# A change to a kernel

A Trainium2 kernel in raw Bass for eight cores. Each change is traced through the code before it is run; then its result is given, and at the end why.

## The inputs

From the reference program:

~~~python
D_MODEL = 1024
BATCH = 8
SEQ = 4096
DEPTH = 1
N_HEADS = 8
HEAD_DIM = 64
D_ATTN = N_HEADS * HEAD_DIM
BLOCK = 256
TOPK = 3
Q_CHUNK = 32
NUM_BUCKETS = 32
MAX_DISTANCE = 128
D_RNN = D_MODEL
RNN_BLOCKS = 16
RNN_BLOCK_DIM = D_RNN // RNN_BLOCKS
CONV_WIDTH = 4
LRU_C = 8.0
D_FF = 4 * D_MODEL
EPS = 1e-6
IN_SPLITS = (D_ATTN, D_ATTN, D_ATTN, D_RNN, D_RNN, D_MODEL, D_MODEL)
D_IN = sum(IN_SPLITS)
kernel_name = "hybrid_moba_rglru_gated_block"
def setup_inputs(seed: int = 0) -> dict:
    key = jax.random.key(seed)
    ks = jax.random.split(key, 20)
    L, D = DEPTH, D_MODEL
    nrm = lambda k, shape, s: jax.random.normal(k, shape, jnp.float32) * s
    u = jax.random.uniform(ks[13], (L, D_RNN), jnp.float32, minval=0.9, maxval=0.999)
    sa = u ** (1.0 / LRU_C)
    lam = jnp.log(sa) - jnp.log1p(-sa)
    return {
        "x": nrm(ks[0], (BATCH, SEQ, D), 1.0),
        "norm1_w": 1.0 + nrm(ks[1], (L, D), 0.02),
        "w_in": nrm(ks[2], (L, D, D_IN), D ** -0.5),
        "b_gate": nrm(ks[3], (L, 2, D), 0.1),
        "q_norm_w": 1.0 + nrm(ks[4], (L, HEAD_DIM), 0.02),
        "k_norm_w": 1.0 + nrm(ks[5], (L, HEAD_DIM), 0.02),
        "rel_bias": nrm(ks[6], (NUM_BUCKETS, N_HEADS), 0.2),
        "conv_w": nrm(ks[7], (L, CONV_WIDTH, D_RNN), CONV_WIDTH ** -0.5),
        "conv_b": nrm(ks[8], (L, D_RNN), 0.02),
        "w_rg_a": nrm(ks[9], (L, RNN_BLOCKS, RNN_BLOCK_DIM, RNN_BLOCK_DIM), RNN_BLOCK_DIM ** -0.5),
        "b_rg_a": nrm(ks[10], (L, D_RNN), 0.1),
        "w_rg_i": nrm(ks[11], (L, RNN_BLOCKS, RNN_BLOCK_DIM, RNN_BLOCK_DIM), RNN_BLOCK_DIM ** -0.5),
        "b_rg_i": nrm(ks[12], (L, D_RNN), 0.1),
        "lru_lambda": lam,
        "w_proj_attn": nrm(ks[14], (L, D_ATTN, D), D_ATTN ** -0.5),
        "w_proj_rnn": nrm(ks[15], (L, D_RNN, D), D_RNN ** -0.5),
        "w_out": nrm(ks[16], (L, D, D), D ** -0.5),
        "norm2_w": 1.0 + nrm(ks[17], (L, D), 0.02),
        "w_ff1": nrm(ks[18], (L, D, D_FF), D ** -0.5),
        "w_ff2": nrm(ks[19], (L, D_FF, D), D_FF ** -0.5),
    }
~~~

## The kernel

This version passes the check below. Parts that the changes do not touch are left out, as marked.

~~~python
import math
import heapq
import contextlib
import numpy as np
import ml_dtypes
import concourse.bass as bass
import concourse.mybir as mybir
from concourse.bass_utils import run_bass_kernel_spmd
F32 = mybir.dt.float32
BF16 = mybir.dt.bfloat16
AF = mybir.ActivationFunctionType
ALU = mybir.AluOpType
AX = mybir.AxisListType
S, D, NH, DH = 4096, 1024, 8, 64
DFF = 4096
NT, CH, NCH, TPC = 32, 512, 8, 4
NB = 16
EPS = 1e-6
NEG = -30000.0
NCORES = 8
class Op:
    __slots__ = ("eng", "fn", "reads", "writes", "dsem", "cost", "lat", "nbytes", "fam", "prio", "nowaw", "tag", "extra", "rate")
class Prog:
    ENGS = ("sync", "scalar", "vector", "gpsimd", "tensor")
    HOP = 120.0
    HOPT = 350.0
    CALM = (60000.0, 330000.0)
    SLACK = 6000.0
    SHARE = {"sync": 0.25, "gpsimd": 0.75}
    FAMS = {"exp": (0,), "tanh": (0, 1), "gelu": (1,), "sqrt": (2,), "ln": (3,), "expln": (3,)}
    def __init__(self):
        self.ops = []
        self.regions = {}
        self.serial = 0
        self.bias = 0.0
        self.latest = {}
    def region(self, name, lo, hi):
        self.serial += 1
        self.regions[name] = (lo, hi, self.serial)
    def add(self, eng, fn, reads=(), writes=(), dsem=None, cost=100.0, lat=0.0, nbytes=0, fam=None, nowaw=False, tag="", extra=(), rate=320.0):
        o = Op()
        o.rate = rate
        o.extra = extra
        o.eng, o.fn, o.reads, o.writes, o.dsem = eng, fn, tuple(reads), tuple(writes), dsem
        o.cost, o.lat, o.nbytes, o.fam, o.nowaw, o.tag = cost, lat, nbytes, fam, nowaw, tag
        o.prio = len(self.ops) + self.bias
        self.ops.append(o)
        for k in o.writes:
            self.latest[k] = len(self.ops) - 1
        return len(self.ops) - 1
    def after(self, *keys):
        return tuple(self.latest[k] for k in keys)
# ... lines 53 to 205 left out
    WGAP = 700.0
# ... lines 207 to 248 left out
    def emit(self, nc, final_keys, filler=None):
# ... lines 250 to 256 left out
        def skip(j, i):
            return ops[j].eng == "tensor" and ops[i].eng == "tensor"
# ... lines 259 to 313 left out
        sems = {s: stack.enter_context(nc.semaphore(s.replace(":", "_"))) for s in names}
# ... lines 315 to 318 left out
        def run(ename, h):
            for i in order[ename]:
                for s, v in waits[i]:
                    h.wait_ge(sems[s], v)
                ins = ops[i].fn(h)
                if sig[i] is not None:
                    ins.then_inc(sems[sig[i][0]], 16 if ops[i].dsem is not None else 1)
            if ename == "sync":
                for s, v in fw.items():
                    h.wait_ge(sems[s], v)
# ... lines 329 to 331 left out
                def _(e):
                    run("sync", e)
                @block.scalar
                def _(e):
                    run("scalar", e)
                @block.vector
                def _(e):
                    run("vector", e)
                @block.gpsimd
                def _(e):
                    run("gpsimd", e)
                @block.tensor
                def _(e):
                    run("tensor", e)
def _t5_bucket(n):
    n = np.maximum(n, 0)
    nf = np.maximum(n, 1).astype(np.float32)
    large = 16 + (np.log(nf / np.float32(16)) / np.float32(math.log(8.0)) * np.float32(16)).astype(np.int32)
    large = np.minimum(large, 31)
    return np.where(n < 16, n, large)
def _host_consts():
    c = {}
    c["c_identb"] = np.eye(128, dtype=np.float32).astype(ml_dtypes.bfloat16)
    G = np.zeros((33, 384), np.float32)
# ... lines 356 to 370 left out
def build_nc():
    nc = bass.Bass("TRN2", target_bir_lowering=False)
    def dt_in(name, shape, dt=F32):
        return nc.dram_tensor(name, list(shape), dt, kind="ExternalInput").ap()
    def scr(name, shape, dt):
        return nc.dram_tensor(name, list(shape), dt, kind="Internal").ap()
# ... lines 377 to 394 left out
    outT_d = nc.dram_tensor("outT", [D, S], F32, kind="ExternalOutput").ap()
    scr_w = scr("scr_w", [NH, 384], BF16)
    bt_s = scr("bt_s", [128, NH * 256], BF16)
    VW = 260
# ... lines 399 to 408 left out
    P = Prog()
    root = contextlib.ExitStack()
    st = [root]
    cur = [0]
    peak = [0]
    def fsize(ap):
        n_ = 1
        for d_ in ap.shape[1:]:
            n_ *= d_
        return n_
    def alloc(name, shape, dtype):
        h = st[-1].enter_context(nc.sbuf_tensor("s_" + name, [128] + list(shape), dtype, align_bytes=64))
        esz = 4 if dtype == F32 else 2
        n_ = esz
        for s_ in shape:
            n_ *= s_
        lo = (cur[0] + 63) // 64 * 64
        cur[0] = lo + n_
        peak[0] = max(peak[0], cur[0])
        P.region(name, lo, lo + n_)
        full = (slice(None),) * (len(shape) + 1)
        return h[full]
    with root:
        banks = [root.enter_context(nc.psum_tensor("bank%d" % i, [128, 512], F32)) for i in range(8)]
        bankf = [b[:, :] for b in banks]
        bankb = [b[:, :].bitcast(BF16) for b in banks]
        def op(eng, meth, reads, writes, tag="", cost=None, **kw):
            lat = 0.0
            fam = None
            if eng == "tensor":
                nmov = fsize(kw["rhs"]) if "rhs" in kw else 128
                c_ = max(nmov / 2.4 + 2.6, 28.0)
                if "rhs" in kw and kw["rhs"].dtype == F32:
                    c_ *= 4
                lat = 170.0
            else:
                ref = kw.get("out", kw.get("ap", kw.get("in_")))
                nel = fsize(ref)
                src = kw.get("in_", kw.get("in0", None))
                ps = any(r[0] == "B" and len(r) == 2 for r in reads)
                if eng == "scalar":
                    nel = max(nel, fsize(src))
                    c_ = (nel + (172 if ps else 224)) / 1.2 + 10.0
                    for p_ in ("scale", "bias"):
                        if p_ in kw and not isinstance(kw[p_], (int, float)):
                            c_ += 90.0
                    lat = 90.0
                elif eng == "vector":
                    if meth == "tensor_reduce":
                        nel = fsize(src)
                    r_ = 1.0
                    if meth in ("tensor_copy", "tensor_scalar", "memset"):
                        if src is not None and src.dtype == BF16 and ref.dtype == BF16:
                            r_ = 0.5
                        elif not ps:
                            r_ = 0.5
                    if meth == "tensor_tensor_scan":
                        r_ = 2.1
                    if meth == "reciprocal":
                        r_ = 6.0
                    c_ = nel * r_ / 0.96 + (150.0 if ps else 130.0)
                    if meth == "scalar_tensor_tensor":
                        c_ += 50.0
                else:
                    c_ = nel * (1.8 if meth == "tensor_tensor" else 1.4) + 150.0
                    if kw.get("op", None) == ALU.pow:
                        c_ = nel * 170.0 + 400.0
                if eng == "scalar" and "func" in kw:
                    fam = {AF.Exp: "exp", AF.Tanh: "tanh", AF.Ln: "ln", AF.Sqrt: "sqrt", AF.Gelu_apprx_tanh: "gelu"}.get(kw["func"])
                    fam = kw.pop("fam", fam)
            if cost is not None:
                c_ = cost
            return P.add(eng, lambda e, m=meth, kw=kw: getattr(e, m)(**kw), reads, writes, cost=c_, lat=lat, fam=fam, tag=tag or (writes[0] if writes else ""))
        def dma(q, out, in_, dsem, reads, writes, nowaw=False, extra=(), rate=320.0):
            esz = 4 if in_.dtype == F32 else 2
            nb = esz * in_.shape[0] * fsize(in_)
            return P.add(q, lambda e: e.dma_start(out=out, in_=in_), reads, writes, dsem=dsem,
                         cost=(1000.0 if q == "gpsimd" else 350.0), nbytes=nb, nowaw=nowaw, tag="dma:" + dsem, extra=extra, rate=(280.0 if q == "gpsimd" else rate))
        identb = alloc("identb", [128], BF16)
        pvec = alloc("pvec", [8, 11], F32)
        nwc = alloc("nwc", [8], F32)
# ... lines 490 to 496 left out
        onesf = alloc("onesf", [128], F32)
        BT = alloc("BT", [NH, 256], BF16)
# ... lines 499 to 501 left out
        st.pop().close()
        cur[0] = base2
        st.append(contextlib.ExitStack())
        wx = [alloc("wx%d" % p, [8, 256], BF16) for p in range(4)]
# ... lines 506 to 509 left out
        NR = 4
        xr = [alloc("xr%d" % i, [CH + 3], F32) for i in range(8)]
        endX = cur[0]
        st.append(contextlib.ExitStack())
        qc0 = alloc("qc0", [NH, CH], BF16)
        kc0 = alloc("kc0", [4, CH], BF16)
        vst2 = alloc("vst2", [NH, VW], BF16)
        vc0 = alloc("vc0", [NH, VW], BF16)
        NPA = 4
        PTa = [alloc("PTa%d" % i, [CH], BF16) for i in range(NPA)]
        otma = alloc("otma", [4, 512], BF16)
        oTa = alloc("oTa", [4, CH], BF16)
        rcpa = alloc("rcpa", [4], F32)
        tabx = alloc("tabx", [NH], F32)
        Gs = alloc("Gs", [384], F32)
        wrow = alloc("wrow", [384], BF16)
        Js = alloc("Js", [128], BF16)
        hk2 = alloc("hk2", [NH, 256], BF16)
        hTe = [alloc("hTe%d" % i, [8, 128], BF16) for i in range(2)]
        endA0 = cur[0]
        st.pop().close()
        cur[0] = endX
        RNAMES = (("cv", CH, F32), ("cvb", CH, BF16), ("rr", CH, F32), ("ii", CH, F32), ("aa", CH, F32), ("gq", CH, F32))
        cv, cvb, rr, ii, aa, gq = [[alloc("%s%d" % (nm, i), [n_], d_) for i in range(NR)] for nm, n_, d_ in RNAMES]
        endR = cur[0]
        assert endA0 <= endR
        NHB = 3
        hTb = [None] * 3
        for i in range(2):
            hTb[i] = alloc("hTb%d" % i, [TPC, 8, 128], BF16)
        NORN = 16
        baseB = baseO = cur[0]
        st.append(contextlib.ExitStack())
        wqkv = [alloc("wqkv%d" % j, [8, 512], BF16) for j in range(3)]
        NXS, NHT = 4, 6
        xs = [alloc("xs%d" % i, [D], F32) for i in range(NXS)]
        hb = [alloc("hb%d" % i, [D], BF16) for i in range(2)]
        junk = alloc("junk", [D], BF16)
        nw = alloc("nw", [D], F32)
        sq = [alloc("sq%d" % i, [512], F32) for i in range(2)]
# ... lines 550 to 552 left out
        kst = [alloc("kstr%d" % i, [4, 256], BF16) for i in range(2)]
        vst = alloc("vst", [NH, VW], BF16)
        stat = alloc("stat", [4], F32)
        mhalf = alloc("mhalf", [16], F32)
# ... lines 557 to 559 left out
        hT = [alloc("hT%d" % i, [8, 128], BF16) for i in range(NHT)]
        pA_peak = cur[0]
        orn, wga, wgr, wpr = [], [], [], []
        tok_tiles = x_d.rearrange("(n p) d -> n p d", p=128)
        def load_x(t, extra=()):
            dma("sync", xs[t % NXS], tok_tiles[t], "x%d" % (t % NXS), [], ["xs%d" % (t % NXS)], extra=extra)
        NE = 8
        kmeans = []
        def hslot(t):
            i = t if t < NE else (t - NE) % NHT
            return (hT[i], "hT%d" % i) if i < NHT else (hTe[i - NHT], "hTe%d" % (i - NHT))
# ... lines 571 to 574 left out
        WORD = (2, 0, 1)
        def load_w(j):
            for i in range(2):
                g = (2 * j + i) % 4
                dma("sync", stg[g], wqkv_d[WORD[j]].rearrange("p (a b) -> p a b", a=8)[:, 4 * i:4 * i + 4, :], "stg%d" % g, [], ["stg%d" % g])
        def cast_w(j):
            for i in range(2):
                g = (2 * j + i) % 4
                w_ = WORD[j]
                op(("gpsimd" if j else "vector", "scalar")[i], ("tensor_copy", "copy")[i], ["stg%d" % g], ["wqkv%d:%d" % (w_, i)], out=wqkv[w_][:, 4 * i:4 * i + 4, :], in_=stg[g])
# ... lines 585 to 599 left out
        def bias_table(late):
            op("vector", "memset", [], ["tabx"], ap=tabx[32:33, :], constant=NEG)
            dma("sync", tabx[0:32, :], relb_d, "c1a", [], ["tabx"], extra=late)
            dma("sync", Gs[0:33, :], cG_d, "c1b", [], ["Gs"], extra=late)
            dma("sync", Js, cJ_d, "c1c", [], ["Js"], extra=late)
        def bias_table1():
            b = tbank()
            op("tensor", "matmul", ["tabx", "Gs"], ["B%d" % b], out=bankf[b][0:8, 0:384], lhsT=tabx[0:33, :], rhs=Gs[0:33, :], start=True, stop=True)
            op("vector", "tensor_copy", ["B%d" % b], ["wrow"], out=wrow[0:8, :], in_=bankf[b][0:8, 0:384])
            dma("sync", scr_w, wrow[0:8, :], "c2", ["wrow"], ["scr_w"])
            dma("sync", hk2, bass.AP(scr_w.tensor, 0, [[1, 128], [384, NH], [1, 256]]), "c3", ["scr_w"], ["hk2"])
        def bias_table2(g):
            b = rbank()
            op("tensor", "matmul", ["hk2", "Js"], ["B%d" % b], out=bankf[b], lhsT=Js, rhs=hk2[:, 2 * g:2 * g + 2, :].rearrange("p a b -> p (a b)"), start=True, stop=True)
            op("vector", "tensor_copy", ["B%d" % b], ["BT"], out=BT[:, 2 * g:2 * g + 2, :], in_=bankf[b].rearrange("p (a b) -> p a b", a=2, b=256))
        def ring(banks_):
            box = [0]
            def take():
                b = banks_[box[0] % len(banks_)]
                box[0] += 1
                return b
            return take
# ... lines 622 to 652 left out
        def HST(t):
            h_, hk = hslot(t)
            dma("sync", h_s[t], h_, "st_" + hk, [hk], ["h_s%d" % t], extra=P.after("wqkv0:1") if t < NE else ())
        def FEmm(t, j):
            h_, hk = hslot(t)
            b = ebank() if t < NE else abank0()
            for dt_ in range(8):
                op("tensor", "matmul", [hk, "wqkv%d:%d" % (j, dt_ // 4)], ["B%d" % b], tag="qkv", out=bankf[b], lhsT=h_[:, dt_, :],
                   rhs=wqkv[j][:, dt_, :], start=(dt_ == 0), stop=(dt_ == 7))
            return b
        def FEv(t):
            c, tl = t // TPC, t % TPC
            v_, vk = (vc0, "vc0") if c == 0 else ((vst2, "vst2"), (vst, "vst"))[c % 2]
            b = FEmm(t, 2)
            op("scalar", "copy", ["B%d" % b], [vk], out=v_[:, :, 0:260].rearrange("p h (t e) -> p h t e", t=4)[:, :, tl, 0:64],
               in_=bankf[b].rearrange("p (a b) -> p a b", a=8, b=64))
            if tl == TPC - 1:
                dma("sync", v_s[:, :, c], v_, vk, [vk], ["v_s%d" % c], rate=200.0)
# ... lines 671 to 712 left out
                def kmean():
                    op("vector", "tensor_reduce", kks, ["kms"], out=kms, in_=k_, axis=AX.X, op=ALU.add)
                    for h2 in range(2):
                        op("vector", "tensor_scalar", ["kms"], ["kmBD:%d" % nb_], out=kmBD[h2 * 64:(h2 + 1) * 64, :, h2, nb_], in0=kms[h2 * 64:(h2 + 1) * 64, :],
                           scalar1=1.0 / 256, scalar2=None, op0=ALU.mult)
# ... lines 718 to 721 left out
        def attention0():
            units = []
            n = [0]
            def unit(h, kt):
                def f():
                    hp = h // 2
                    q0 = kt * 128
                    nq = CH - q0
                    nb_ = min(256, nq)
                    pi = n[0] % NPA
                    n[0] += 1
                    op("tensor", "matmul", ["kc0:%d" % kt] + ["qc0:%d" % i for i in range(kt, 4)], ["B6"], tag="S0", out=bankf[6][:, 0:nq],
                       lhsT=kc0[:, hp, q0:q0 + 128], rhs=qc0[:, h, q0:CH], start=True, stop=True)
                    op("vector", "tensor_tensor", ["B6", "BT"], ["B6"], tag="bias0", out=bankf[6][:, 0:nb_], in0=bankf[6][:, 0:nb_], in1=BT[:, h, 0:nb_], op=ALU.add)
                    op("scalar", "activation", ["B6"], ["PTa%d" % pi], out=PTa[pi][:, 0:nq], in_=bankf[6][:, 0:nq], func=AF.Exp, fam="expln")
                    for qt in range(kt, 4):
                        op("tensor", "matmul", ["PTa%d" % pi, "vc0"], ["B5"], tag="AV0", out=bankf[5][:, qt * 65:(qt + 1) * 65],
                           lhsT=PTa[pi][:, (qt - kt) * 128:(qt - kt + 1) * 128], rhs=vc0[:, h, kt * 65:(kt + 1) * 65], start=(kt == 0 and qt == 0),
                           stop=(kt == 3), skip_group_check=True)
                    if kt == 3:
                        o4 = bankf[5][:, 0:260].rearrange("p (a b) -> p a b", a=4, b=65)
                        op("vector", "reciprocal", ["B5"], ["rcpa"], out=rcpa, in_=o4[:, :, 64])
                        op("vector", "tensor_tensor", ["B5", "rcpa"], ["otma:%d" % h], out=otma[:, :, h * 64:(h + 1) * 64], in0=o4[:, :, 0:64],
                           in1=rcpa.unsqueeze(2).to_broadcast([128, 4, 64]), op=ALU.mult)
                return f
            def fin(qt):
                def f():
                    b = 5 + qt % 2
                    for g in range(4):
                        op("tensor", "transpose", ["otma:%d" % h for h in range(NH)] + ["identb"], ["B%d" % b], tag="oT0", out=bankb[b][:, g * 128:(g + 1) * 128],
                           in_=otma[:, qt, g * 128:(g + 1) * 128], identity=identb)
                    op("vector", "tensor_copy", ["B%d" % b], ["oTa:%d" % qt], out=oTa[:, :, qt * 128:(qt + 1) * 128],
                       in_=bankb[b][:, 0:512].rearrange("p (a b) -> p a b", a=4, b=128))
                    if qt == 3:
                        dma("sync", oT_s, oTa, "oTa", ["oTa:%d" % i for i in range(4)], ["oT_s"])
                return f
            return [unit(h, kt) for h in range(NH) for kt in range(4)] + [fin(qt) for qt in range(4)]
        wB = []
        for p in range(4):
# ... lines 761 to 765 left out
        def HLOAD(c):
            i = c % NHB
            dma("sync", hTb[i], h_s.rearrange("t p a b -> p t a b")[:, c * TPC:(c + 1) * TPC], "hTb%d" % i, ["h_s%d" % t for t in range(c * TPC, (c + 1) * TPC)], ["hTb%d" % i])
        def RNN(c, cts, bank):
            hk = ["hTb%d" % (c % NHB)]
            h_ = hTb[c % NHB]
            for ct in cts:
                r = ct % NR
                p = ct // 2
                o_ = (ct % 2) * 128
                bx, by = bank(), bank()
                for b, w_, wk in ((bx, wx[p], "wx%d" % p), (by, wy[p], "wy%d" % p)):
                    for dt_ in range(8):
                        op("tensor", "matmul", hk + [wk], ["B%d" % b], tag="xy", out=bankf[b], lhsT=w_[:, dt_, o_:o_ + 128], rhs=h_[:, :, dt_, :],
                           start=(dt_ == 0), stop=(dt_ == 7))
                if c == 0:
                    op("vector", "memset", [], ["xr%d:h" % ct], ap=xr[ct][:, 0:3], constant=0.0)
                else:
                    op("vector", "tensor_copy", ["xr%d:m" % ct], ["xr%d:h" % ct], out=xr[ct][:, 0:3], in_=xr[ct][:, CH:CH + 3])
                op("scalar", "copy", ["B%d" % bx], ["xr%d:m" % ct], out=xr[ct][:, 3:CH + 3], in_=bankf[bx])
                op("scalar", "activation", ["B%d" % bx, "pvec"], ["cv%d" % r], out=cv[r], in_=bankf[bx], func=AF.Identity, scale=pvec[:, ct, 3:4],
                   bias=pvec[:, ct, 4:5])
                op("scalar", "activation", ["B%d" % by], ["gq%d" % r], out=gq[r], in_=bankf[by], func=AF.Gelu_apprx_tanh)
                for j in range(3):
                    op("vector", "scalar_tensor_tensor", ["xr%d:m" % ct, "xr%d:h" % ct, "pvec", "cv%d" % r], ["cv%d" % r], out=cv[r], in0=xr[ct][:, j:j + CH],
                       scalar=pvec[:, ct, j:j + 1], in1=cv[r], op0=ALU.mult, op1=ALU.add)
                op("gpsimd", "tensor_copy", ["cv%d" % r], ["cvb%d" % r], out=cvb[r], in_=cv[r])
        def RNN2(c, g, bank):
            cts = range(NR * g, NR * g + NR)
            for ct in cts:
                r = ct % NR
                ba, bi = bank(), bank()
                op("tensor", "matmul", ["cvb%d" % r, "wbda"], ["B%d" % ba], tag="ai", out=bankf[ba], lhsT=wbda[:, ct, :], rhs=cvb[r], start=True, stop=True)
                op("tensor", "matmul", ["cvb%d" % r, "wbdi"], ["B%d" % bi], tag="ai", out=bankf[bi], lhsT=wbdi[:, ct, :], rhs=cvb[r], start=True, stop=True)
                op("scalar", "activation", ["B%d" % ba, "hbias"], ["rr%d" % r], out=rr[r], in_=bankf[ba], func=AF.Tanh, scale=0.5, bias=hbias[:, ct, 0:1])
                op("scalar", "activation", ["B%d" % bi, "hbias"], ["ii%d" % r], out=ii[r], in_=bankf[bi], func=AF.Tanh, scale=0.5, bias=hbias[:, ct, 1:2])
            for ct in cts:
                r = ct % NR
                op("scalar", "activation", ["rr%d" % r, "nsp"], ["aa%d" % r], out=aa[r], in_=rr[r], func=AF.Exp, scale=nsp[:, ct:ct + 1], bias=nsp[:, ct:ct + 1])
                op("vector", "tensor_scalar", ["aa%d" % r], ["aa%d" % r], out=aa[r], in0=aa[r], scalar1=1.0, scalar2=None, op0=ALU.min)
                op("gpsimd", "tensor_tensor", ["aa%d" % r], ["rr%d" % r], out=rr[r], in0=aa[r], in1=aa[r], op=ALU.mult)
            for ct in cts:
                r = ct % NR
                op("scalar", "activation", ["rr%d" % r], ["rr%d" % r], out=rr[r], in_=rr[r], func=AF.Sqrt, scale=-0.25, bias=0.25)
            for ct in cts:
                r = ct % NR
                op("vector", "scalar_tensor_tensor", ["ii%d" % r, "rr%d" % r], ["ii%d" % r], out=ii[r], in0=ii[r], scalar=1.0, in1=rr[r], op0=ALU.add, op1=ALU.mult)
                op("vector", "tensor_tensor", ["ii%d" % r, "cv%d" % r], ["cv%d" % r], out=cv[r], in0=ii[r], in1=cv[r], op=ALU.mult)
                op("vector", "tensor_tensor_scan", ["aa%d" % r, "cv%d" % r, "hstate", "hstate:%d" % ct], ["ii%d" % r], out=ii[r], data0=aa[r], data1=cv[r],
                   initial=hstate[:, ct:ct + 1], op0=ALU.mult, op1=ALU.add)
                op("vector", "tensor_copy", ["ii%d" % r], ["hstate:%d" % ct], out=hstate[:, ct:ct + 1], in_=ii[r][:, CH - 1:CH])
        def RNN3(c, g):
            for ct in range(NR * g, NR * g + NR):
                r = ct % NR
                so = (c * 8 + ct) % NORN
                op("gpsimd", "tensor_tensor", ["ii%d" % r, "gq%d" % r], ["orn%d" % so], out=orn[so], in0=ii[r], in1=gq[r], op=ALU.mult)
        for t in range(4):
            FEn(t)
# ... lines 824 to 887 left out
        cur[0] = baseB
        st.append(contextlib.ExitStack())
        orn += [alloc("orn%d" % i, [CH], BF16) for i in range(8)]
        baseC = cur[0]
# ... lines 892 to 894 left out
        def gatew(p):
            wgr[p] = alloc("wgr%d" % p, [8, 256], BF16)
            wpr[p] = alloc("wpr%d" % p, [8, 256], BF16)
# ... lines 898 to 906 left out
        cur[0] = baseD
# ... lines 908 to 919 left out
        dbank = ring([0, 1, 2, 3, 4, 5, 6, 7])
        def GA(c, m, bank):
            h_ = hTb[c % NHB]
            p, o_ = m // 2, (m % 2) * 128
# ... lines 924 to 936 left out
            dma("sync", t1_s[c, m], ta, tk, [tk], ["t1_s%d_%d" % (c, m)])
        def GR(c, m, bank):
            h_ = hTb[c % NHB]
            p, o_ = m // 2, (m % 2) * 128
            s = m % 2
            sos = [(c * 8 + i) % NORN for i in range(8)]
            b = bank()
            for dt_ in range(8):
                op("tensor", "matmul", ["hTb%d" % (c % NHB), "wgr%d" % p], ["B%d" % b], tag="gate", out=bankf[b], lhsT=wgr[p][:, dt_, o_:o_ + 128], rhs=h_[:, :, dt_, :],
                   start=(dt_ == 0), stop=(dt_ == 7))
            ta, tk = (t2[s], "t2_%d" % s) if c < NCH - 1 else t6[m % 6]
            op("scalar", "activation", ["B%d" % b, "hbias"], [tk], out=ta, in_=bankf[b], func=AF.Tanh, scale=0.5, bias=hbias[:, m, 3:4])
            b = bank()
            for kt in range(8):
                op("tensor", "matmul", ["orn%d" % sos[kt], "wpr%d" % p], ["B%d" % b], tag="pr", out=bankf[b], lhsT=wpr[p][:, kt, o_:o_ + 128],
                   rhs=orn[sos[kt]], start=(kt == 0), stop=(kt == 7))
            op("vector", "scalar_tensor_tensor", ["B%d" % b, tk], [tk], out=ta, in0=ta, scalar=1.0, in1=bankf[b], op0=ALU.add, op1=ALU.mult)
            if c == 0:
                dma("sync", t1x[s], t1_s[0, m], "t1x%d" % s, ["t1_s0_%d" % m], ["t1x%d" % s])
                op("gpsimd", "tensor_tensor", ["t2_%d" % s, "t1x%d" % s], ["mst%d" % s], out=mst[s], in0=t2[s], in1=t1x[s], op=ALU.add)
                dma("sync", mT_s[:, m, :], mst[s], "mst%d" % s, ["mst%d" % s], ["mT_s%d" % m])
                return
            dma("sync", rm_s[c, m], ta, tk, [tk], ["rm_s%d_%d" % (c, m)])
        wslab = [0]
        def WCAST(key):
            if wslab[0] < 16:
                i = wslab[0]
                dma("gpsimd", wff_s[i], wff_d[i], "wc%d" % (i % 4), [], ["wff_s%d" % i, "wcq%d" % (i % 4)], extra=P.after(key))
                wslab[0] += 1
        def WPS(p):
            dma("gpsimd", wps[p], wpa_d.rearrange("p (k n) -> p k n", k=4)[:, :, p * 256:(p + 1) * 256], "wps%d" % p, [], ["wps%d" % p])
        dma("sync", oTb, oT_s, "oTb", ["oT_s"], ["oTb"])
        for p in range(4):
            dma("gpsimd", wga[p], wr_d[2, p].rearrange("p (a b) -> p a b", a=8), "wga%d" % p, [], ["wga%d" % p])
            WPS(p)
        def WGR(p, key):
            dma("gpsimd", wgr[p], wr_d[3, p].rearrange("p (a b) -> p a b", a=8), "wgr%d" % p, [], ["wgr%d" % p], extra=P.after(key))
            dma("gpsimd", wpr[p], wpr_d[p].rearrange("p (a b) -> p a b", a=8), "wpr%d" % p, [], ["wpr%d" % p], extra=P.after(key))
        def stageB(s, g, between=None):
            if s + g > 0:
                RNN(s, range(NR * g, NR * g + NR), dbank)
            if g == 0 and 0 < s < NCH - 1:
                HLOAD(s + 1)
            for half in range(2):
                for m in range(4 * g + 2 * half, 4 * g + 2 * half + 2):
                    GA(s, m, dbank)
                    if s > 0:
                        GR(s - 1, m, dbank)
                if half == 0:
                    if between is not None:
                        between()
                    if s + g > 0:
                        RNN2(s, g, dbank)
                    RNN3(s, g)
            if s == 0:
                for p in (2 * g, 2 * g + 1):
                    WGR(p, "orn%d" % (4 * g + 3))
            if s == 1:
                if g == 0:
                    dma("gpsimd", wpo_s[:, 0:4 * D], wpa_d, "wc0", [], ["wpo_s0", "wcq0"], extra=P.after("orn8"))
                else:
                    dma("gpsimd", wpo_s[:, 4 * D:12 * D], wo_d, "wc1", [], ["wpo_s1", "wcq1"], extra=P.after("orn12"))
            elif s > 1:
                for _ in range(2):
                    WCAST("orn%d" % ((s * 8 + 4 * g) % NORN))
        for s in range(NCH):
            for g in range(2):
                if (s, g) != (NCH - 1, 1):
                    stageB(s, g)
        st.pop().close()
        st.pop().close()
        cur[0] = base2
        st.append(contextlib.ExitStack())
        wo = alloc("wo", [8, D], BF16)
        mT = alloc("mT", [8, CH], BF16)
        kTr = [alloc("kTr0", [S], BF16)]
        sqt = [alloc("sqt%d" % i, [CH], F32) for i in range(2)]
        alloc("gap", [16], F32)
        NX1 = 12
        x1T = [alloc("x1T%d" % i, [CH], F32) for i in range(8)]
        rcp = alloc("rcp", [4], F32)
        assert cur[0] <= endX, (cur[0], endX)
        qp = [alloc("qp%d" % i, [4, CH], BF16) for i in (1, 0)][::-1]
        kTr.append(alloc("kTr1", [S], BF16))
        Vr = [alloc("Vr%d" % i, [2 * NCH * VW], BF16) for i in range(2)]
        otm = alloc("otm", [4, 512], BF16)
        gm = alloc("gm", [NH, 16], F32)
        top8 = alloc("top8", [NH, 8], F32)
        sel = [alloc("sel%d" % i, [TPC, NH, 16], F32) for i in range(2)]
        accO = alloc("acc", [2, 4, 65], F32)
        tmpo = alloc("tmpo", [4, 65], F32)
        assert cur[0] <= endR, (cur[0], endR)
        NPT = 8
        PT = [alloc("PT%d" % i, [CH], BF16) for i in range(4)]
        ss = alloc("ss", [CH], F32)
        rs2 = alloc("rs2", [CH], F32)
        assert cur[0] <= endR + 8192, (cur[0], endR)
        wpa = alloc("wpa", [4, D], BF16)
        alloc("gap2", [(endR + 16384 - cur[0]) // 2], BF16)
        PT += [alloc("PT%d" % i, [CH], BF16) for i in (4, 5)]
        oT = [None, alloc("oT1", [4, CH], BF16)]
        NRL = 2
        rl = [alloc("rl0", [CH], F32)]
        assert cur[0] == baseC, (cur[0], baseC)
        h2T = alloc("h2T", [8, CH], BF16)
        NW = 4
        wsl2 = alloc("wsl2", [4096], BF16)
        wsl = [alloc("wsl%d" % i, [4096], BF16) for i in range(2)] + [wsl2]
        uT = alloc("uT", [16, CH], BF16)
        wsl.append(alloc("wsl3", [4096], BF16))
        x1T += [alloc("x1T%d" % i, [CH], F32) for i in range(8, NX1)]
        oT[0] = alloc("oT0", [4, CH], BF16)
        t1r = [alloc("t1r%d" % i, [CH], F32) for i in range(2)]
        rmr = [alloc("rmr%d" % i, [CH], F32) for i in range(2)]
        rl.append(alloc("rl1", [CH], F32))
        PT += [alloc("PT%d" % i, [CH], BF16) for i in (6, 7)]
        p2_peak = cur[0]
        SB = [0, 1, 2, 3]
        OB = 4
        DB = [5, 6, 7]
        gctr, pctr, hctr = [0], [0], [0]
        def gbank():
            b = DB[gctr[0] % 3]
            gctr[0] += 1
            return b
        def QLOAD(c):
            dma("sync", qp[c % 2], q_s[c], "qp%d" % (c % 2), ["q_s%d_0" % c, "q_s%d_1" % c], ["qp%d" % (c % 2)])
        def GM(c, tl):
            s = c % 2
            b = (c * TPC + tl) // 2
            bk = OB
            for hp in range(4):
                op("tensor", "matmul", ["qp%d" % s] + ["kmBD:%d" % i for i in range(b)] + ["kmBD"], ["B%d" % bk], tag="gm", out=bankf[bk][:, hp * 32:(hp + 1) * 32],
                   lhsT=qp[s][:, hp, tl * 128:(tl + 1) * 128], rhs=kmBD[:, hp, :, :].rearrange("p a b -> p (a b)"), start=True, stop=True)
            op("vector", "tensor_tensor", ["B%d" % bk, "mtab"], ["gm"], out=gm, in0=bankf[bk][:, 0:128].rearrange("p (a b) -> p a b", a=8, b=16),
               in1=mtab[:, b, :].unsqueeze(1).to_broadcast([128, 8, 16]), op=ALU.add)
            for h in range(NH):
                op("vector", "max", ["gm"], ["top8:%d" % h], cost=150.0, out=top8[:, h, :], in_=gm[:, h, :])
            op("vector", "tensor_tensor", ["gm"] + ["top8:%d" % h for h in range(NH)], ["sel%d:%d" % (s, tl)], out=sel[s][:, tl], in0=gm,
               in1=top8[:, :, 2:3].to_broadcast([128, 8, 16]), op=ALU.is_ge)
        kvuse = [[], []]
        def KVLOAD(c, p):
# ... lines 1079 to 1090 left out
        def PACK(c):
            return {1: 4, 2: 2, 3: 2}.get(c, 1)
        def attention(c):
# ... lines 1094 to 1100 left out
                def scores(ks, tiles):
                    def f(e):
                        for kt, j in tiles:
                            q0 = max(0, kt - 4 * c) * 128
                            for h2 in range(2):
                                ins = e.matmul(out=bankf[SB[2 * j + h2]][:, 0:CH - q0], lhsT=kTr[ks][h2 * 64:(h2 + 1) * 64, (pi_ * (4 * c + 4) + kt) * 128:(pi_ * (4 * c + 4) + kt + 1) * 128],
                                               rhs=qp[s][h2 * 64:(h2 + 1) * 64, p, q0:CH], start=True, stop=True)
                        return ins
                    return f
# ... lines 1110 to 1189 left out
            def fin(qt):
                def f():
                    bk = OB
                    for g in range(4):
                        op("tensor", "transpose", ["otm:%d" % h for h in range(NH)] + ["identb"], ["B%d" % bk], tag="oT", out=bankb[bk][:, g * 128:(g + 1) * 128],
                           in_=otm[:, qt, g * 128:(g + 1) * 128], identity=identb)
                    op("vector", "tensor_copy", ["B%d" % bk], ["oT%d:%d" % (s, qt)], out=oT[s][:, :, qt * 128:(qt + 1) * 128],
                       in_=bankb[bk][:, 0:512].rearrange("p (a b) -> p a b", a=4, b=128))
                return f
# ... lines 1199 to 1202 left out
        def WLOAD():
            i = wctr[0]
            if i >= NCH * 16:
                return
            wctr[0] += 1
            s = i % NW
            dma("sync", wsl[s], wff_s[i % 16], "wsl%d" % s, ["wff_s%d" % (i % 16)], ["wsl%d" % s])
        def gating(c):
            s = c % 2
            def unit(m):
                def f():
                    r = m % 2
                    ta, tk, ra, rk = t1r[r], "t1r%d" % r, rmr[r], "rmr%d" % r
                    dma("sync", ta, t1_s[c, m], tk, ["t1_s%d_%d" % (c, m)], [tk])
                    dma("sync", ra, rm_s[c, m], rk, ["rm_s%d_%d" % (c, m)], [rk])
                    b = gbank()
                    for kt in range(4):
                        op("tensor", "matmul", ["oT%d:%d" % (s, i) for i in range(4)] + ["wpa"], ["B%d" % b], tag="pa", out=bankf[b], lhsT=wpa[:, kt, m * 128:(m + 1) * 128],
                           rhs=oT[s][:, kt, :], start=(kt == 0), stop=(kt == 3))
                    op("vector", "scalar_tensor_tensor", ["B%d" % b, tk], [tk], out=ta, in0=ta, scalar=1.0, in1=bankf[b], op0=ALU.add, op1=ALU.mult)
                    op("gpsimd" if m % 2 == 0 else "vector", "tensor_tensor", [tk, rk], ["mT:%d" % m], out=mT[:, m, :], in0=ta, in1=ra, op=ALU.add)
                return f
            return [(870.0, unit(m)) for m in range(8)]
        def outproj(c):
            def unit(dt_):
                def f():
                    xi = (c * 8 + dt_) % NX1
                    xk = "x1T%d" % xi
                    dma("sync", x1T[xi], xT_d[dt_ * 128:(dt_ + 1) * 128, c * CH:(c + 1) * CH], "xl%d" % xi, [], [xk])
                    b = gbank()
                    for kt in range(8):
                        op("tensor", "matmul", ["mT:%d" % i for i in range(8)] + ["wo:0", "wo:1"], ["B%d" % b], tag="op", out=bankf[b], lhsT=wo[:, kt, dt_ * 128:(dt_ + 1) * 128],
                           rhs=mT[:, kt, :], start=(kt == 0), stop=(kt == 7))
                    op("vector", "scalar_tensor_tensor", ["B%d" % b, xk], [xk], out=x1T[xi], in0=bankf[b], scalar=0.5, in1=x1T[xi], op0=ALU.mult, op1=ALU.add)
                    if dt_ == 0:
                        op("scalar", "activation", [xk], ["ss"], out=ss, in_=x1T[xi], func=AF.Square, scale=D ** -0.5)
                    else:
                        q_ = dt_ % 2
                        op("scalar", "activation", [xk], ["sqt%d" % q_], out=sqt[q_], in_=x1T[xi], func=AF.Square, scale=D ** -0.5)
                        op("vector" if dt_ == 7 else "gpsimd", "tensor_tensor", ["sqt%d" % q_, "ss"], ["ss"], out=ss, in0=ss, in1=sqt[q_], op=ALU.add)
                    if dt_ == 7:
                        b2 = gbank()
                        op("tensor", "matmul", ["ss", "onesf"], ["B%d" % b2], tag="nrm", out=bankf[b2], lhsT=onesf, rhs=ss, start=True, stop=True)
                        op("scalar", "activation", ["B%d" % b2], ["rs2"], out=rs2, in_=bankf[b2], func=AF.Ln, bias=EPS)
                        op("scalar", "activation", ["rs2"], ["rs2"], out=rs2, in_=rs2, func=AF.Exp, scale=-0.5, fam="expln")
                        for d2 in range(8):
                            xj = (c * 8 + d2) % NX1
                            op("vector", "scalar_tensor_tensor", ["x1T%d" % xj, "rs2", "nwc"], ["h2T:%d" % d2], out=h2T[:, d2, :], in0=x1T[xj], scalar=nwc[:, d2:d2 + 1],
                               in1=rs2, op0=ALU.mult, op1=ALU.mult)
                return f
            return [(1750.0, unit(dt_)) for dt_ in range(8)]
        wuse = [0]
        rctr = [0]
        def W1(c, half):
            def unit(f_):
                def f():
                    if f_ % 4 == 0:
                        WLOAD()
                    s = wuse[0] % NW
                    if f_ % 4 == 3:
                        wuse[0] += 1
                    w_ = wsl[s].rearrange("p (a b) -> p a b", a=8)
                    b = gbank()
                    r = rctr[0] % NRL
                    rctr[0] += 1
                    for dt_ in range(8):
                        op("tensor", "matmul", ["h2T:%d" % dt_, "wsl%d" % s], ["B%d" % b], tag="W1", out=bankf[b], lhsT=w_[:, dt_, (f_ % 4) * 128:(f_ % 4 + 1) * 128],
                           rhs=h2T[:, dt_, :], start=(dt_ == 0), stop=(dt_ == 7))
                    op("scalar", "activation", ["B%d" % b], ["rl%d" % r], out=rl[r], in_=bankf[b], func=AF.Relu)
                    op("gpsimd" if f_ % 3 == 2 else "vector", "tensor_tensor", ["rl%d" % r], ["uT:%d" % f_], out=uT[:, f_, :], in0=rl[r], in1=rl[r], op=ALU.mult)
                return f
            return [(1730.0, unit(f_)) for f_ in range(16)]
        def W2(c, half):
            def unit(dt_):
                def f():
                    if dt_ % 2 == 0:
                        WLOAD()
                    s = wuse[0] % NW
                    if dt_ % 2 == 1:
                        wuse[0] += 1
                    w_ = wsl[s].rearrange("p (a b c) -> p a b c", a=2, b=16)
                    xi = (c * 8 + dt_) % NX1
                    xk = "x1T%d" % xi
                    b = gbank()
                    for f_ in range(16):
                        op("tensor", "matmul", ["uT:%d" % f_, "wsl%d" % s], ["B%d" % b], tag="W2", out=bankf[b], lhsT=w_[:, dt_ % 2, f_, :],
                           rhs=uT[:, f_, :], start=(f_ == 0), stop=(f_ == 15))
                    op("vector", "tensor_tensor", ["B%d" % b, xk], [xk], out=x1T[xi], in0=bankf[b], in1=x1T[xi], op=ALU.add)
                    if half == 1:
                        dma("sync", outT_d[dt_ * 128:(dt_ + 1) * 128, c * CH:(c + 1) * CH], x1T[xi], "xs%d" % xi, [xk], ["out%d_%d" % (c, dt_)])
                return f
            return [(3460.0, unit(dt_)) for dt_ in range(8)]
        gbank7 = ring([5, 6, 7])
        at1 = attention(1)
        kv1 = KVLOAD
        first = []
        def KVLOAD(c, h):
            return first.pop() if first else kv1(c, h)
        wpo = wpo_s.rearrange("p (a b) -> p a b", a=12)
        def early():
            for i in range(2):
                dma("sync", mT[:, 4 * i:4 * i + 4, :], mT_s[:, 4 * i:4 * i + 4, :], "mT%d" % i, ["mT_s%d" % m for m in range(4 * i, 4 * i + 4)], ["mT:%d" % m for m in range(4 * i, 4 * i + 4)])
                dma("sync", wo[:, 4 * i:4 * i + 4, :], wpo[:, 4 + 4 * i:8 + 4 * i, :], "wo", ["wpo_s1"], ["wo:%d" % i])
        stageB(NCH - 1, 1, early)
        for _, f in outproj(0):
            f()
        at1.pop(0)[1]()
        first.append(kv1(1, 0))
        def gate1u(m):
            def f():
                GR(NCH - 1, m, gbank7)
            return f
        dense = []
        marks = {}
        def extend(us):
            dense.extend(us)
        for m in range(8):
            extend([(3460.0, gate1u(m))])
            if m in (1, 3, 6):
                dense.append((0.0, WLOAD))
        dense.append((0.0, lambda: dma("sync", wpa, wpo[:, 0:4, :], "wpa", ["wpo_s0"], ["wpa"])))
        for c in range(NCH):
            nx = c + 1 < NCH
            extend(W1(c, 0))
            extend(W2(c, 0))
            w1 = W1(c, 1)
            w2 = W2(c, 1)
            if nx:
                ga = gating(c + 1)
                for i in range(16):
                    extend([w1[i]])
                    if i % 2 == 0:
                        if i == 0:
                            marks[c + 1] = len(dense)
                        extend([ga[i // 2]])
                o_ = outproj(c + 1)
                extend(o_[0:4])
                extend(w2[0:5])
                extend(o_[4:8])
                extend(w2[5:8])
            else:
                extend(w1)
                extend(w2)
        queue = [(u[0], u[1], 1) for u in at1]
        for c in range(2, NCH):
            for u in attention(c):
                queue.append((u[0], u[1], c))
        dcum = [0.0]
        for w, _ in dense:
# ... lines 1352 to 1365 left out
        def fill(e, b):
            return e.matmul(out=bankf[b], lhsT=ones, rhs=ones.unsqueeze(1).to_broadcast([128, 4, 128]), start=True, stop=True)
# ... lines 1368 to 1373 left out
    def f(a):
        return np.ascontiguousarray(np.asarray(a, dtype=np.float32))
    def ktile(w, cols):
        k, n = w.shape
        return np.ascontiguousarray(w.reshape(k // 128, 128, n // cols, cols).transpose(2, 1, 0, 3)).reshape(n // cols, 128, (k // 128) * cols)
# ... lines 1379 to 1413 left out
def kernel(**inputs):
    x = np.asarray(inputs["x"], dtype=np.float32)
    shared = _prep_inputs(inputs)
    nc = build_nc()
    in_maps = []
    for i in range(NCORES):
        m = dict(shared)
        m["x"] = np.ascontiguousarray(x[i])
        m["xT"] = np.ascontiguousarray(x[i].T)
        in_maps.append(m)
    res = run_bass_kernel_spmd(nc, in_maps, core_ids=list(range(NCORES)))
    return np.stack([np.ascontiguousarray(np.asarray(r["outT"], dtype=np.float32).T) for r in res.results], axis=0)
~~~

## The check

Each version is built for the chip and then run in the instruction-level simulator with its race detector on. The run must end, and the outputs must be finite and agree with the reference within bounds. A version can fail by a data race, a semaphore race, a deadlock, NaN or inf, wrong values, a read of memory that it has not written, or a refusal by the build. The simulator fills memory that was never written with NaN and refuses most reads of bytes that still belong to an earlier tile.

## Change 1, to the kernel above

~~~diff
--- before.py
+++ after.py
@@ -537,6 +537,8 @@
         hTb = [None] * 3
         for i in range(2):
             hTb[i] = alloc("hTb%d" % i, [TPC, 8, 128], BF16)
+            if i == 0:
+                alloc("gaph", [64], BF16)
         NORN = 16
         baseB = baseO = cur[0]
         st.append(contextlib.ExitStack())
@@ -790,7 +792,7 @@
                     op("vector", "scalar_tensor_tensor", ["xr%d:m" % ct, "xr%d:h" % ct, "pvec", "cv%d" % r], ["cv%d" % r], out=cv[r], in0=xr[ct][:, j:j + CH],
                        scalar=pvec[:, ct, j:j + 1], in1=cv[r], op0=ALU.mult, op1=ALU.add)
                 op("gpsimd", "tensor_copy", ["cv%d" % r], ["cvb%d" % r], out=cvb[r], in_=cv[r])
-        def RNN2(c, g, bank):
+        def RNN2(c, g, bank, between=None):
             cts = range(NR * g, NR * g + NR)
             for ct in cts:
                 r = ct % NR
@@ -799,6 +801,8 @@
                 op("tensor", "matmul", ["cvb%d" % r, "wbdi"], ["B%d" % bi], tag="ai", out=bankf[bi], lhsT=wbdi[:, ct, :], rhs=cvb[r], start=True, stop=True)
                 op("scalar", "activation", ["B%d" % ba, "hbias"], ["rr%d" % r], out=rr[r], in_=bankf[ba], func=AF.Tanh, scale=0.5, bias=hbias[:, ct, 0:1])
                 op("scalar", "activation", ["B%d" % bi, "hbias"], ["ii%d" % r], out=ii[r], in_=bankf[bi], func=AF.Tanh, scale=0.5, bias=hbias[:, ct, 1:2])
+            if between is not None:
+                between()
             for ct in cts:
                 r = ct % NR
                 op("scalar", "activation", ["rr%d" % r, "nsp"], ["aa%d" % r], out=aa[r], in_=rr[r], func=AF.Exp, scale=nsp[:, ct:ct + 1], bias=nsp[:, ct:ct + 1])
@@ -972,7 +976,7 @@
         def WGR(p, key):
             dma("gpsimd", wgr[p], wr_d[3, p].rearrange("p (a b) -> p a b", a=8), "wgr%d" % p, [], ["wgr%d" % p], extra=P.after(key))
             dma("gpsimd", wpr[p], wpr_d[p].rearrange("p (a b) -> p a b", a=8), "wpr%d" % p, [], ["wpr%d" % p], extra=P.after(key))
-        def stageB(s, g, between=None):
+        def stageB(s, g, between=None, between2=None):
             if s + g > 0:
                 RNN(s, range(NR * g, NR * g + NR), dbank)
             if g == 0 and 0 < s < NCH - 1:
@@ -986,7 +990,7 @@
                     if between is not None:
                         between()
                     if s + g > 0:
-                        RNN2(s, g, dbank)
+                        RNN2(s, g, dbank, between2)
                     RNN3(s, g)
             if s == 0:
                 for p in (2 * g, 2 * g + 1):
@@ -1016,29 +1020,31 @@
         x1T = [alloc("x1T%d" % i, [CH], F32) for i in range(8)]
         rcp = alloc("rcp", [4], F32)
         assert cur[0] <= endX, (cur[0], endX)
-        qp = [alloc("qp%d" % i, [4, CH], BF16) for i in (1, 0)][::-1]
+        h2T = alloc("h2T", [8, CH], BF16)
         kTr.append(alloc("kTr1", [S], BF16))
-        Vr = [alloc("Vr%d" % i, [2 * NCH * VW], BF16) for i in range(2)]
+        oT = [None, alloc("oT1", [4, CH], BF16)]
+        PT = [alloc("PT5", [CH], BF16)]
+        qp = [alloc("qp0", [4, CH], BF16)]
+        Vr = [None, alloc("Vr1", [2 * NCH * VW], BF16)]
         otm = alloc("otm", [4, 512], BF16)
-        gm = alloc("gm", [NH, 16], F32)
-        top8 = alloc("top8", [NH, 8], F32)
         sel = [alloc("sel%d" % i, [TPC, NH, 16], F32) for i in range(2)]
         accO = alloc("acc", [2, 4, 65], F32)
         tmpo = alloc("tmpo", [4, 65], F32)
-        assert cur[0] <= endR, (cur[0], endR)
         NPT = 8
-        PT = [alloc("PT%d" % i, [CH], BF16) for i in range(4)]
+        alloc("gap1", [(endR - (cur[0] + 63) // 64 * 64) // 2], BF16)
+        assert cur[0] == endR, (cur[0], endR)
+        Vr[0] = alloc("Vr0", [2 * NCH * VW], BF16)
+        wpa = alloc("wpa", [4, D], BF16)
+        PT = [alloc("PT%d" % i, [CH], BF16) for i in range(5)] + PT
+        NRL = 2
+        rl = [alloc("rl0", [CH], F32)]
+        gm = alloc("gm", [NH, 16], F32)
+        top8 = alloc("top8", [NH, 8], F32)
+        alloc("gap2", [(baseC - (cur[0] + 63) // 64 * 64) // 2], BF16)
+        assert cur[0] == baseC, (cur[0], baseC)
+        qp.append(alloc("qp1", [4, CH], BF16))
         ss = alloc("ss", [CH], F32)
         rs2 = alloc("rs2", [CH], F32)
-        assert cur[0] <= endR + 8192, (cur[0], endR)
-        wpa = alloc("wpa", [4, D], BF16)
-        alloc("gap2", [(endR + 16384 - cur[0]) // 2], BF16)
-        PT += [alloc("PT%d" % i, [CH], BF16) for i in (4, 5)]
-        oT = [None, alloc("oT1", [4, CH], BF16)]
-        NRL = 2
-        rl = [alloc("rl0", [CH], F32)]
-        assert cur[0] == baseC, (cur[0], baseC)
-        h2T = alloc("h2T", [8, CH], BF16)
         NW = 4
         wsl2 = alloc("wsl2", [4096], BF16)
         wsl = [alloc("wsl%d" % i, [4096], BF16) for i in range(2)] + [wsl2]
@@ -1223,7 +1229,16 @@
                     op("gpsimd" if m % 2 == 0 else "vector", "tensor_tensor", [tk, rk], ["mT:%d" % m], out=mT[:, m, :], in0=ta, in1=ra, op=ALU.add)
                 return f
             return [(870.0, unit(m)) for m in range(8)]
-        def outproj(c):
+        def outproj(c, later=None):
+            def norm():
+                b2 = gbank()
+                op("tensor", "matmul", ["ss", "onesf"], ["B%d" % b2], tag="nrm", out=bankf[b2], lhsT=onesf, rhs=ss, start=True, stop=True)
+                op("scalar", "activation", ["B%d" % b2], ["rs2"], out=rs2, in_=bankf[b2], func=AF.Ln, bias=EPS)
+                op("scalar", "activation", ["rs2"], ["rs2"], out=rs2, in_=rs2, func=AF.Exp, scale=-0.5, fam="expln")
+                for d2 in range(8):
+                    xj = (c * 8 + d2) % NX1
+                    op("vector", "scalar_tensor_tensor", ["x1T%d" % xj, "rs2", "nwc"], ["h2T:%d" % d2], out=h2T[:, d2, :], in0=x1T[xj], scalar=nwc[:, d2:d2 + 1],
+                       in1=rs2, op0=ALU.mult, op1=ALU.mult)
             def unit(dt_):
                 def f():
                     xi = (c * 8 + dt_) % NX1
@@ -1241,14 +1256,10 @@
                         op("scalar", "activation", [xk], ["sqt%d" % q_], out=sqt[q_], in_=x1T[xi], func=AF.Square, scale=D ** -0.5)
                         op("vector" if dt_ == 7 else "gpsimd", "tensor_tensor", ["sqt%d" % q_, "ss"], ["ss"], out=ss, in0=ss, in1=sqt[q_], op=ALU.add)
                     if dt_ == 7:
-                        b2 = gbank()
-                        op("tensor", "matmul", ["ss", "onesf"], ["B%d" % b2], tag="nrm", out=bankf[b2], lhsT=onesf, rhs=ss, start=True, stop=True)
-                        op("scalar", "activation", ["B%d" % b2], ["rs2"], out=rs2, in_=bankf[b2], func=AF.Ln, bias=EPS)
-                        op("scalar", "activation", ["rs2"], ["rs2"], out=rs2, in_=rs2, func=AF.Exp, scale=-0.5, fam="expln")
-                        for d2 in range(8):
-                            xj = (c * 8 + d2) % NX1
-                            op("vector", "scalar_tensor_tensor", ["x1T%d" % xj, "rs2", "nwc"], ["h2T:%d" % d2], out=h2T[:, d2, :], in0=x1T[xj], scalar=nwc[:, d2:d2 + 1],
-                               in1=rs2, op0=ALU.mult, op1=ALU.mult)
+                        if later is None:
+                            norm()
+                        else:
+                            later.append(norm)
                 return f
             return [(1750.0, unit(dt_)) for dt_ in range(8)]
         wuse = [0]
@@ -1303,11 +1314,14 @@
             for i in range(2):
                 dma("sync", mT[:, 4 * i:4 * i + 4, :], mT_s[:, 4 * i:4 * i + 4, :], "mT%d" % i, ["mT_s%d" % m for m in range(4 * i, 4 * i + 4)], ["mT:%d" % m for m in range(4 * i, 4 * i + 4)])
                 dma("sync", wo[:, 4 * i:4 * i + 4, :], wpo[:, 4 + 4 * i:8 + 4 * i, :], "wo", ["wpo_s1"], ["wo:%d" % i])
-        stageB(NCH - 1, 1, early)
-        for _, f in outproj(0):
-            f()
-        at1.pop(0)[1]()
+            at1.pop(0)[1]()
+        norm0 = []
+        def early2():
+            for _, f in outproj(0, norm0):
+                f()
+        stageB(NCH - 1, 1, early, early2)
         first.append(kv1(1, 0))
+        norm0.pop()()
         def gate1u(m):
             def f():
                 GR(NCH - 1, m, gbank7)
~~~

### Trace

1. Hunks in order.
 - `gaph`, 128 B, goes between `hTb0` and `hTb1`, so `hTb1`, `baseB` and `baseC` rise by 128.
 - `RNN2` takes a callback, run after the gate matmuls and Tanh ops and before the Exp loop.
 - `stageB` passes `between2`.
 - Phase-2 layout: `h2T` moves to the front, `Vr0` to `endR`. `wpa`, `PT0..4`, `rl0`, `gm`, `top8` follow, and `qp1`, `ss`, `rs2` sit at `baseC`.
 - `outproj` can defer its norm tail.
 - `at1.pop(0)` moves into `early`, `outproj(0)` into `early2`, and the norm follows `kv1(1, 0)`.

2. Sizes around `endR`. Let E be `endX` rounded up to 64. The R arrays take 4 × (5 × 2048 + 1024) = 45056, so endR = E + 45056, aligned. `hTb0` is 4·8·128·2 = 8192 at endR, `gaph` 128, `hTb1` 8192, so baseB = endR + 16512. Eight orn slots of 1024 give baseC = endR + 24704. `Vr0` is 2·8·260·2 = 8320, exactly `hTb0` plus `gaph`. `wpa` then covers exactly `hTb1` and ends at baseB. The extra 128 B explains itself.

3. Does the part before endR fit? From S0 (after `rcp`, rounded): h2T 8192, kTr1 8192, oT1 4096, PT5 1024, qp0 4096, Vr1 8320, otm 4096, sel 4096, acc 2080 rounded to 2112, tmpo 1040. The sum is 45264, or 45312 rounded. This exceeds 45056 by 256, so S0 must be at least 256 below E. Phase 2 up to `rcp` is 16384 + 8192 + 8192 + 4096 + 64 + 16384 + 16 = 53328, rounded 53376. The earlier contents are wx 16384, xr 8 × 2112 = 16896, and some unseen lines. If those hold wy 16384, wbda/wbdi at 2048 each and `hstate` 64, E is base2 + 53824, S0 is 448 below E, and `gap1` has 96 elements. The old layout needed 45136 and passed `cur[0] <= endR`, so S0 was already at least 128 lower than E. Without wbda/wbdi in that space its `endX` assertion would have failed by far. The fit is likely, with part of the evidence unprinted.

4. The block after baseB: PT0..4 5120, rl0 2048, gm 512, top8 256, total 7936. `gap2` gets 256 B (128 elements) and the equality assertion holds. From baseC: qp1 4096 + ss 2048 + rs2 2048 = 8192, the exact size of the removed `h2T`, so later tensors keep their offset from baseC.

5. Total space. From baseC the tensors add to 8192 + 8192 + 16384 + 16384 + 8192 + 8192 + 4096 + 4096 + 4096 + 2048 + 2048 = 81920. base2 + 53824 + 45056 + 24704 + 81920 = base2 + 205504. The Trainium skill's SBUF page leaves about 208 KiB usable, so base2 may be up to about 7,300. Visible constants are BT 4096, onesf 512, identb 256, pvec 384, nwc 64; the rest is unprinted, and plausible sizes for mtab, kmBD and the small vectors bring it near 7000. The 128 B growth probably fits. Phase A grows by 128 as well; its total cannot be formed.

6. `outproj(0)` inside `RNN2`. What does stageB(7, 1) still touch afterwards? Exp, min, square, Sqrt, scan on rr/ii/aa/cv, then `RNN3` on ii/gq, then `GA(7, 6..7)` and `GR(6, 6..7)`. The latter read hTb[6 % 3] = hTb0, hTb1, orn slots (48 + i) % 16 = 0..7, and weight pairs p = 3. `outproj(0)` writes x1T0..7, sqt, ss and three banks. x1T starts at base2 + 36928, inside xr, whose last readers were in `RNN(7, ...)`, added earlier. sqt at base2 + 32768..36864 would cover wbda/wbdi, whose matmuls are all added before the callback. So those overlays follow their last readers in program order.

7. Would ss clobber hTb0? In the old place, endR + 4096 region, it would have, with `GR(6, 6)` still to come. The new place is baseC + 4096. The tenants there are in left-out lines; the old `h2T` was written there before the eight `GR(7, m)` units, so nothing those need lives there. What stays open is whether the p = 3 gate data for GA/GR 6, 7 is there. If wga0 and wga1 come first, both are finished: stageB(7, 1) uses m = 4..7 only.

8. `at1.pop(0)` in `early`, ahead of RNN2. If this unit ran `GM`, gm/top8 at baseB + 7168 would overwrite orn7 before `GR(6, 6)`, and sel would fall in gq. The `attention` lines are left out. It cannot call `KVLOAD`: `first` is filled only afterwards with the (1, 0) result. A lone `QLOAD(1)` fits, writing only qp1 at baseC, which was moved to exactly the same freed area. q_s1 was written in phase A. On that reading nothing live is hit.

9. Deferred norm. `later.append(norm)` runs once, at dt_ = 7; `norm0.pop()()` finds it. Its writes go to h2T, S0..S0 + 8192, over the xr7 tail and cv0..3. The last cv reader is the scan in RNN2, already added. x1T0..7 are not reused before it, and rs2 and ss persist. For c > 0 `later` is None and the norm runs in place as before.

10. `kv1(1, 0)` follows stageB, so a Vr0 load over hTb0 comes after GR(6, 7). Gates `GR(7, m)` read hTb[7 % 3] = hTb1, not touched by Vr0's 8320 bytes. orn slots 8..15 are not the ones under PT0..4 and rl0. `wpa` is loaded after all eight gate units in `dense`. Vr1 covers R arrays that are dead.

11. Waits. Every access in the moved code still goes through `op` or `dma` with the same keys, and `alloc` records each new range by name and bytes. `emit` derives waits; its inner lines are left out, but no hand-made semaphore was altered. Banks 5..7 are shared by dbank and gbank under the same `B%d` keys, and each outproj bank is read before its next `start=True`. PT is ordered [0..4] + [5] + [6, 7], indices matching names. New operands keep dtype and engine; none puts gpsimd on PSUM.

12. Weighing. The riskiest access is the early qp1/ss write at baseC while GA/GR for m = 6, 7 remain; the size-exact move, `qp.append(alloc("qp1", [4, CH], BF16))`, after `cur[0] == baseC`, together with the finished p = 0, 1 weights, closes it on the probable layout. Next come gap1 and total space, then a hidden GM in unit 0. No printed line yields a failure, so a pass is forecast.

Verdict before the run: it passes the check (chance of passing: 77 in 100).

### Result

The version passed the check. It also gave the right result on a Trainium2 chip.

## Why change 1 passed

A near version failed with a data race:

~~~text
RaceCondition: Single-core race (core 0)
WRITE(s_orn7) without proper synchronization with prior op WRITE(s_qp1) that updates d_qp1 to 16, but this WRITE only waited on d_qp1 >= 0. The prior op is SDMA packets on HWDGE queue of SP (qSPDynamicHW) engines 0,1,2,3,4,5,6,7,8,9,10,11,12,13,14,15 (#238 on engine 0).
Prior Instruction I-504 :  SP DMACopy out=[dt.bfloat16@s_qp1_set:[[2048, 128], [1, 2048]]] in=[dt.bfloat16@q_s_set+262144:[[2048, 128], [1, 2048]]] queue=qSPDynamicHW mode=Copy oob_is_err=True cce_op=AluOpType.bypass single_packet=False ant_dge_precooked=True  update:S[d_qp1]+=16
[cut]
~~~

From that version to this one:

~~~diff
--- before.py
+++ after.py
@@ -1032,5 +1032,6 @@
         tmpo = alloc("tmpo", [4, 65], F32)
         NPT = 8
-        cur[0] = max(cur[0], endR)
+        alloc("gap1", [(endR - (cur[0] + 63) // 64 * 64) // 2], BF16)
+        assert cur[0] == endR, (cur[0], endR)
         Vr[0] = alloc("Vr0", [2 * NCH * VW], BF16)
         wpa = alloc("wpa", [4, D], BF16)
@@ -1040,6 +1041,6 @@
         gm = alloc("gm", [NH, 16], F32)
         top8 = alloc("top8", [NH, 8], F32)
-        assert cur[0] <= baseC, (cur[0], baseC)
-        cur[0] = baseC
+        alloc("gap2", [(baseC - (cur[0] + 63) // 64 * 64) // 2], BF16)
+        assert cur[0] == baseC, (cur[0], baseC)
         qp.append(alloc("qp1", [4, CH], BF16))
         ss = alloc("ss", [CH], F32)
~~~

`alloc` places each tensor twice. `nc.sbuf_tensor(..., align_bytes=64)` fixes the real address, and `cur[0]` feeds `P.region`, the range from which, likely (its lines are left out), overlap waits are derived. The deciding rule comes from this code: the two must agree. They part if `cur[0]` is raised with nothing allocated.

The near version does that twice, with `cur[0] = max(cur[0], endR)` and `cur[0] = baseC`. `Vr0` through `top8` come to 24448 bytes from endR, against 24704 at baseC. So the second jump alone puts the real `qp1` 256 bytes below its recorded start. The first adds 192 more if the unprinted tensors are as estimated.

The message matches. The source offset 262144 = 128·4·512 is `q_s[1]`, loaded into s_qp1. The write of s_orn7 waited only for `d_qp1 >= 0`, so no edge tied the two. `RNN3` writes slot 7 only for even c, last in stageB(6, 1), so every such write is added before the load in `early`; the message has the load as the prior op, so it was run ahead of a write that it should have followed.

Here `alloc("gap1", ...)` and `alloc("gap2", ...)` consume the bytes in both accounts. The asserts on `endR` and `baseC` check the counter. Recorded overlaps are then the real ones, and the early load at baseC stays clear of orn7.

The trace in hindsight. The forecast was right. Step 4 counted the deciding 256 B of `gap2`, and step 12 picked qp1 at baseC as riskiest. Step 11 relied on "`alloc` records each new range by name and bytes" without asking whether the record equals the real address.

Step 8 is false in "It cannot call `KVLOAD`": with `first` empty, `first.pop() if first else kv1(c, h)` would still load.

The other printed sums recount correctly. Steps 3, 5, 6 and 7 rested partly on unprinted tensors, and step 8 on a guess about unit 0. The near message confirms a q_s[1] load into qp1, though not that it is unit 0's only work. The pass settles the fit and the early qp1 and ss writes.

To carry over. When a change re-lays out SBUF with a hand-kept cursor beside a real stack allocator, check that every upward cursor jump is matched by an allocation of the same bytes. Otherwise later tensors get dependency ranges that differ from their real addresses.
